# A change to a kernel

A Trainium2 kernel in raw Bass for eight cores. Each change is traced through the code before it is run; then its result is given, and at the end why.

## The inputs

From the reference program:

~~~python
D_MODEL = 1024
BATCH = 1
SEQ = 512
DEPTH = 1
HEAD_DIM = 64
ROPE_THETA = 10000.0
EPS = 1e-6
SWA_Q_HEADS = 8
SWA_KV_HEADS = 2
SWA_WINDOW = 128
SWA_BLOCK = 128
MOBA_HEADS = 8
MOBA_BLOCK = 256
MOBA_TOPK = 3
MOBA_Q_CHUNK = 16
GLA_HEADS = 4
GLA_DK = 64
GLA_DV = 128
GLA_GATE_RANK = 16
GLA_TAU = 16.0
GLA_CHUNK = 64
N_BRANCH = 3
SWA_WIDTH = SWA_Q_HEADS * HEAD_DIM
MOBA_WIDTH = MOBA_HEADS * HEAD_DIM
GLA_WIDTH = GLA_HEADS * GLA_DV
D_FF = -(-8 * D_MODEL // (3 * 256)) * 256
IN_SIZES = (
    SWA_Q_HEADS * HEAD_DIM, SWA_KV_HEADS * HEAD_DIM, SWA_KV_HEADS * HEAD_DIM,
    MOBA_HEADS * HEAD_DIM, MOBA_HEADS * HEAD_DIM, MOBA_HEADS * HEAD_DIM,
    GLA_HEADS * GLA_DK, GLA_HEADS * GLA_DK, GLA_HEADS * GLA_DV,
    GLA_GATE_RANK, GLA_HEADS * GLA_DV,
    N_BRANCH * D_MODEL,
)
D_IN = sum(IN_SIZES)
kernel_name = "hybrid_swa_moba_gla_block"
_drawn_inputs = setup_inputs
def setup_inputs(seed: int = 0) -> dict:
    key = jax.random.key(seed)
    ks = jax.random.split(key, 24)
    f32 = jnp.float32
    nrm = lambda k, shape, scale: jax.random.normal(k, shape, f32) * scale
    gain = lambda k, shape: 1.0 + 0.05 * jax.random.normal(k, shape, f32)
    return {
        "x": nrm(ks[0], (BATCH, SEQ, D_MODEL), 1.0),
        "positions": jnp.broadcast_to(jnp.arange(SEQ, dtype=jnp.int32), (BATCH, SEQ)),
        "attn_norm": gain(ks[1], (DEPTH, D_MODEL)),
        "w_in": nrm(ks[2], (DEPTH, D_MODEL, D_IN), D_MODEL ** -0.5),
        "swa_q_norm": gain(ks[3], (DEPTH, HEAD_DIM)),
        "swa_k_norm": gain(ks[4], (DEPTH, HEAD_DIM)),
        "swa_sinks": nrm(ks[5], (DEPTH, SWA_Q_HEADS), 0.5),
        "moba_q_norm": gain(ks[6], (DEPTH, HEAD_DIM)),
        "moba_k_norm": gain(ks[7], (DEPTH, HEAD_DIM)),
        "gla_w_alpha": nrm(ks[8], (DEPTH, GLA_GATE_RANK, GLA_HEADS * GLA_DK), GLA_GATE_RANK ** -0.5),
        "gla_b_alpha": nrm(ks[9], (DEPTH, GLA_HEADS * GLA_DK), 0.1),
        "gla_out_norm": gain(ks[10], (DEPTH, GLA_DV)),
        "w_branch_swa": nrm(ks[11], (DEPTH, SWA_WIDTH, D_MODEL), SWA_WIDTH ** -0.5),
        "w_branch_moba": nrm(ks[12], (DEPTH, MOBA_WIDTH, D_MODEL), MOBA_WIDTH ** -0.5),
        "w_branch_gla": nrm(ks[13], (DEPTH, GLA_WIDTH, D_MODEL), GLA_WIDTH ** -0.5),
        "w_out": nrm(ks[14], (DEPTH, D_MODEL, D_MODEL), D_MODEL ** -0.5),
        "ffn_norm": gain(ks[15], (DEPTH, D_MODEL)),
        "w_ffn_gate": nrm(ks[16], (DEPTH, D_MODEL, D_FF), D_MODEL ** -0.5),
        "w_ffn_up": nrm(ks[17], (DEPTH, D_MODEL, D_FF), D_MODEL ** -0.5),
        "w_ffn_down": nrm(ks[18], (DEPTH, D_FF, D_MODEL), D_FF ** -0.5),
    }
def setup_inputs(seed=0):
    import zlib
    import numpy as np
    out = dict(_drawn_inputs(seed))
    spreads = {}
    factors = {'swa_q_norm': 8.0,
     'swa_k_norm': 8.0,
     'swa_sinks': 200.0,
     'moba_q_norm': 8.0,
     'moba_k_norm': 8.0,
     'gla_b_alpha': 3.664,
     'gla_out_norm': 2.91}
    for name, (base, spread) in spreads.items():
        noise = np.random.default_rng([zlib.crc32(name.encode()), seed]).standard_normal(out[name].shape)
        drawn = base * np.exp(spread * noise) if base else spread * noise
        out[name] = __import__('jax').numpy.asarray(drawn.astype(out[name].dtype))
    for name, factor in factors.items():
        out[name] = (out[name] * factor).astype(out[name].dtype)
    return out
~~~

## The kernel

This version passes the check below. Parts that the changes do not touch are left out, as marked.

~~~python
from contextlib import ExitStack
import numpy as np
import concourse.bass as bass
from concourse import mybir
F32 = mybir.dt.float32
F32R = mybir.dt.float32r
BF16 = mybir.dt.bfloat16
I32 = mybir.dt.int32
ALU = mybir.AluOpType
ACT = mybir.ActivationFunctionType
AX_X = mybir.AxisListType.X
NCORES = 8
P = 128
D = 1024
S = 512
OWN = S // NCORES
T = S // P
K = D // P
HD = 64
HEADS = 8
KV = 2
PAIRS = HEADS // 2
GH, GDK, GDV = 4, 64, 128
GK = GH * GDK
RANK = 16
F = 2816
FH = F // 2
FK = F // P
WIN = 2 * P
EPS = 1e-6
NEG = -1e30
PAST = S - OWN
C_QA, C_KA, C_VA, C_QB, C_KB, C_VB = 0, 512, 640, 768, 1280, 1792
C_QG, C_KG, C_VG, C_LOW, C_R, C_GATE = 2304, 2560, 2816, 3328, 3344, 3856
KGA_W = GK + RANK
PANELS = [("kga", K, KGA_W, 4, 2), ("kb", K, 512, 4, 2), ("q", K, 1024, 0, 2), ("gate0", K, 1024, 0, 2),
# ... lines 37 to 40 left out
FW = [512, 512, FH - 1024]
# ... lines 42 to 44 left out
CHUNK = 8192
SLOTS = 11
MORE_SLOTS = [("rope", ("gate1", 2)), ("keys_T", ("gate1", 4)), ("linear_values", ("gate2", 4)), ("decays", ("gate2", 4)),
              ("first_rests", ("vb", 0)), ("first_rows", ("vb", 0)), ("last_rests", ("vb", K - 1)),
              ("last_rows", ("vb", K - 1)), ("probabilities", ("br2", 2))]
MORE_SLOT = {}
ALL_SLOTS = SLOTS
# ... lines 52 to 54 left out
CHUNKS = []
AT = {}
STEP = {}
DONE = {}
CHUNK_STEP = []
# ... lines 60 to 76 left out
STREAM = _off
KV_STEPS = [(name, k, w) for name, kt, w, blocks, _ in PANELS if blocks for k in range(kt)]
KV_AT = {(name, k): n for n, (name, k, w) in enumerate(KV_STEPS)}
HI_RING = 4
PLACE = []
AT_ONCE = -1
# ... lines 83 to 90 left out
    _s, _dep = _free.pop(0)
    _uses[_s] += 1
    PLACE.append((_s, _uses[_s], _dep))
XT_AFTER = {0: (1, 2), 1: (3, 4), 2: (5, 6), 3: (7,)}
WARM_UP = 8
COLS = [slice(0, 256), slice(256, 512)]
HALVES_ORDER = [0, 1, 4, 5, 2, 3, 6, 7]
SS_Q = T * HEADS
Q_FG, Q_GQ, Q_GKB, Q_GKA, Q_SINK, Q_GLAG, NQ = 0, 8, 72, 136, 200, 204, 205
def build_layer(nc, x_T, x_own, pos, attn_gain, small_in, w_alpha, key_bias, weights, out):
    ctx = ExitStack()
    with ctx:
        def sem(name):
            return ctx.enter_context(nc.semaphore(name))
        R_RING = 16512
        R_H = R_RING + SLOTS * CHUNK
        R_WHI = R_H + 2 * K * S * 4
        R_ROPE = R_WHI + HI_RING * 2048
        R_LA = R_ROPE + 8192
        R_KB = R_LA + 8192
        R_VG = R_KB + T * 512 * 4
        R_REST = R_VG + T * 512 * 4
        assert K * S * 2 == CHUNK
        def at(name, shape, dt, offset):
            return nc.alloc_sbuf_tensor_at(name, shape, dt, offset=offset)
        R_VB = R_REST
        R_KGA = R_VB + T * 512 * 4
        R_KT = R_KGA + T * GK * 4
# ... lines 119 to 133 left out
        ropa = at("ropa", [P, 2, HEADS, HD], F32, R_ROPE)
        ropb = at("ropb", [P, 2, HEADS, HD], F32, R_ROPE + 4096)
        kmask = at("kmask", [P, S], F32, R_LA)
        la = at("la", [P, T + 2, GK], F32, R_LA)
        sp = at("sp", [P, T, GK], F32, R_LA + 4096)
        ex = at("ex", [P, T, GK], F32, R_LA + 4096)
        ang = at("ang", [P, 3, T + 1, HD // 2], F32, R_LA + 4096)
        turns = at("turns", [P, T + 1, HD // 2], F32, R_LA + 4096 + 1920)
        invf = at("invf", [P, HD // 2], F32, R_LA + 4096 + 2560)
        xT = at("xT", [P, K, S], F32, R_KB)
        kb = at("kb", [P, T, HEADS, HD], F32, R_KB)
        vg = at("vg", [P, T, 512], F32, R_VG)
        off = [R_REST]
        def small(name, shape, dt=F32):
            n = 1
            for v in shape[1:]:
                n *= v
            t = at(name, shape, dt, off[0])
            off[0] += -(-n * (2 if dt == BF16 else 4) // 32) * 32
            return t
# ... lines 154 to 170 left out
        R_KAT = off[0]
        kaT = small("kaT", [P, WIN])
        yaT = at("yaT", [P, PAIRS, OWN], F32, R_KAT)
        R_QT = off[0]
# ... lines 175 to 178 left out
        hO = small("hO", [P, K, OWN])
# ... lines 180 to 184 left out
        R_LOW = off[0]
        alT = small("alT", [P, P])
        low = small("low", [P, T, 32])
        wal = small("wal", [P, GK])
        sr = at("sr", [P, 2 * GDV], F32, R_LOW)
        ycT = at("ycT", [P, GH, OWN], F32, R_LOW + 1024)
        R_CTK = off[0]
        ctk = small("ctk", [P, T, HD])
        stk = small("stk", [P, T, HD])
        tg2 = at("tg2", [P, 512], F32, R_CTK)
        cta = small("cta", [P, 2, HD])
        sta = small("sta", [P, 2, HD])
        ctq = small("ctq", [P, HD])
        stq = small("stq", [P, HD])
        gcol = small("gcol", [P, K])
        posi = small("posi", [P, T + 1], I32)
        posf = small("posf", [P, T + 1])
        sm = small("sm", [P, NQ])
        mask_m = small("mask_m", [P, S], BF16)
        mask_w = small("mask_w", [P, WIN], BF16)
        ident = small("ident", [P, P])
# ... lines 206 to 208 left out
        ones = small("ones", [P, P])
# ... lines 210 to 218 left out
        rr = small("rr", [P, 9])
# ... lines 220 to 225 left out
        qn = qf[:, :].rearrange("p (h d) -> p h d", d=HD)
        PS = ctx.enter_context(nc.psum_tensor("PS", [P, 8, 512], F32))
        w_landed = [sem(f"w_landed{s}") for s in range(ALL_SLOTS)]
        xT_landed = [sem(f"xT_landed{n}") for n in range(K)]
        gain_landed, pos_landed, small_landed = sem("gain_landed"), sem("pos_landed"), sem("small_landed")
        r_ready, r2_ready = sem("r_ready"), sem("r2_ready")
        bias_landed, own_landed = sem("bias_landed"), sem("own_landed")
        out_landed = [sem(f"out_landed{n}") for n in range(2)]
        pe_steps = sem("pe_steps")
        hi_done, lo_done = sem("hi_done"), sem("lo_done")
        act_seq, dve_seq, pool_seq = sem("act_seq"), sem("dve_seq"), sem("pool_seq")
        consts, freqs, ones_set = sem("consts"), sem("freqs"), sem("ones_set")
# ... lines 238 to 265 left out
        BANK = {"q": 0, "gate0": 1, "gate1": 0, "rqg": 4, "gate2": 0, "br0": 4, "br2": 3, "br1": 7, "out": 3,
                "fg0": 4, "fu0": 5, "fg1": 6, "fu1": 7, "fg2": 0, "fu2": 1, "down": 4}
        KV_BANK = {"kga": (0, 1, 2, 3), "kb": (4, 5, 6, 7), "kva": (0, 0), "vg": (6, 7, 1, 5), "vb": (6, 7, 1, 5)}
        PM_BANK = (6, 7, 1, 5)
        PMT_BANK = (3, 0, 2, 4)
        PW_BANK = (2, 3)
        T_BANK = (2, 0)
        BANK2 = {"br1": 5, "out": 6}
        def rows_of(i, h):
            half = h if i < 2 else 1 - h
            return slice(half * OWN, (half + 1) * OWN)
        def slot_of(name, k, c0, c1):
            chunk, first = AT[name, k]
            return ring[PLACE[chunk][0]][:, first + c0:first + c1]
        def lo_of(name, k, w):
            chunk, first = AT[name, k]
            return ring_lo[PLACE[chunk][0]][:, first:first + w]
        def landed(engine, name, k):
            chunk, first = AT[name, k]
            if first == 0:
                s, use, _ = PLACE[chunk]
                engine.wait_ge(w_landed[s], 16 * use)
        @block.sync
        def _(sp_):
            def load_xT(k):
                sp_.dma_start(xT[:, k, :], x_T[k, :, :]).then_inc(xT_landed[k], 16)
            load_xT(0)
            for i, (first, cols) in enumerate(CHUNKS):
                s, use, dep = PLACE[i]
                if dep != AT_ONCE:
                    sp_.wait_ge(pe_steps, CHUNK_STEP[dep])
                if dep == AT["vb", 0][0] and PLACE[i - 1][2] != dep:
                    sp_.dma_start(x_ab[:, :], x_own).then_inc(own_landed, 16)
                src = bass.AP(weights.tensor, first, [[cols, P], [1, cols]])
                sp_.dma_start(ring[s][:, 0:cols], src).then_inc(w_landed[s], 16)
                for k in XT_AFTER.get(i, ()):
                    load_xT(k)
                if i == 5:
                    sp_.dma_start(sm[:, :], small_in).then_inc(small_landed, 16)
                    sp_.dma_start(wal[:, :], w_alpha).then_inc(small_landed, 16)
            for n, c in enumerate(COLS):
                sp_.wait_ge(y_final, n + 1)
                sp_.dma_start(out[:, c], x_ab[:, c]).then_inc(out_landed[n], 16)
            for n in range(2):
                sp_.wait_ge(out_landed[n], 16)
        @block.gpsimd
        def _(pool):
            G = nc.gpsimd
            seq = [0]
            def link(ins):
                seq[0] += 1
                ins.then_inc(pool_seq, 1)
                pool.wait_ge(pool_seq, seq[0])
            def keep(tile, op, base, step, mult, fill):
                n = tile.shape[1]
                return G.affine_select(out=tile, in_=tile, compare_op=op, fill=fill, base=base,
                                       pattern=[[step, n]], channel_multiplier=mult)
            link(G.memset(ident[:, :], 0.0))
            keep(ident[:, :], ALU.not_equal, 0, -1, 1, 1.0).then_inc(consts, 1)
            after, own, past = raw_m[:, 0, :], raw_m[:, 1, :], raw_m[:, 3, :]
            G.memset(raw_m[:, 0:3, :], 1.0)
            G.memset(ctri[:, :], 1.0)
            G.memset(past, 0.0)
            G.memset(am[:, :, :], 0.0)
            link(G.memset(fold[:, :], 0.0))
            keep(after, ALU.is_gt, 0, -1, 1, 0.0)
            keep(own[:, 0:OWN], ALU.is_gt, 0, -1, 1, 0.0)
            keep(own[:, OWN:P], ALU.is_ge, OWN, 1, -1, 0.0)
            for d in (0, OWN, -OWN):
                link(keep(fold[:, :], ALU.not_equal, d, -1, 1, 1.0))
            link(G.memset(past[0:OWN, :], 1.0))
            link(G.memset(own[OWN:P, 0:OWN], 0.0))
            link(G.memset(own[0:OWN, OWN:P], 0.0))
            for h in range(2):
                link(keep(ctri[h * OWN:(h + 1) * OWN, :], ALU.is_ge, 0, 1, -1, 0.0))
            link(G.tensor_copy(identb[:, :], ident[:, :]))
            for n, m in enumerate((after_m, own_m, ones_r, past_m)):
                G.tensor_copy(m[:, :], raw_m[:, n, :])
            G.tensor_copy(cmask[:, :], ctri[:, :]).then_inc(consts, 1)
            pool.wait_ge(consts, 2)
            pool.wait_ge(bias_landed, 16)
            for h in range(2):
                rows = slice(h * OWN, (h + 1) * OWN)
                link(keep(kmask[rows, PAST:S], ALU.is_ge, 0, -1, 1, NEG))
            link(G.tensor_copy(mask_m[:, :], kmask[:, :]))
            for h in range(2):
                rows = slice(h * OWN, (h + 1) * OWN)
                link(keep(kmask[rows, S - WIN:S], ALU.is_gt, S - WIN - PAST + P, 1, -1, NEG))
            G.tensor_copy(mask_w[:, :], kmask[:, S - WIN:S]).then_inc(consts, 1)
        @block.scalar
        def _(act):
            A = nc.scalar.activation
            seq = [0]
            def link(ins):
                seq[0] += 1
                ins.then_inc(act_seq, 1)
                act.wait_ge(act_seq, seq[0])
            act.dma_start(gcol[:, :], attn_gain).then_inc(gain_landed, 16)
            act.dma_start(posi[:, :], pos).then_inc(pos_landed, 16)
            act.dma_start(kmask[:, :], key_bias.to_broadcast([P, S])).then_inc(bias_landed, 16)
            def round_hi(ns):
                for n in ns:
                    name, k, w = KV_STEPS[n]
                    landed(act, name, k)
                    if n >= HI_RING:
                        act.wait_ge(pe_steps, STEP[KV_STEPS[n - HI_RING][:2]])
                    A(whi[n % HI_RING][:, 0:w], slot_of(name, k, 0, w), ACT.Copy).then_inc(hi_done, 1)
            def steps(name):
                return range(KV_AT[name, 0], KV_AT[name, 0] + K)
            act.wait_ge(gain_landed, 16)
            for k in range(K):
                act.wait_ge(xT_landed[k], 16)
                A(hT_h[:, k, :], xT[:, k, :], ACT.Copy, scale=gcol[:, k:k + 1]).then_inc(hT_hi, 1)
                round_hi(steps("kga")[k:k + 1])
            for k in range(K):
                if k % 2 == 0:
                    round_hi(steps("kb")[k // 2:k // 2 + 1])
                sq = sq_a[:, k, :] if k < K // 2 else sq_b[:, k - K // 2, :]
                A(sq, xT[:, k, :], ACT.Square).then_inc(x_squared, 1)
            act.wait_ge(ang_ready, 1)
            A(ang[:, 0:2, :, :], ang[:, 0:2, :, :], ACT.Sin).then_inc(sin_done, 1)
# ... lines 387 to 389 left out
            for t in range(T):
                act.wait_ge(pe_steps, DONE["kb", t])
                A(kb[:, t, :, :], PS[:, KV_BANK["kb"][t], :].rearrange("p (h d) -> p h d", d=HD), ACT.Copy,
                  scale=rr[:, t:t + 1])
                A(kb_sq[:, t, :], PS[:, KV_BANK["kb"][t], :], ACT.Square, scale=rr[:, t:t + 1]).then_inc(kb_out, 1)
            round_hi(steps("kva")[:4])
            act.wait_ge(pe_steps, DONE["q", 0])
            A(qf[:, :], PS[:, 0, :], ACT.Copy, scale=rr[:, 4:5]).then_inc(q_out, 1)
            act.wait_ge(z_read, 1)
            last = A(sp[:, :, :], PS[:, 4:8, 0:GK], ACT.Abs)
            link(last)
            link(A(sp[:, :, :], sp[:, :, :], ACT.Exp, scale=-1.0))
            A(sp[:, :, :], sp[:, :, :], ACT.Ln, bias=1.0).then_inc(soft_done, 1)
            round_hi(steps("kva")[4:])
            act.wait_ge(la_ready, 1)
            A(la_h[:, :, :], la[:, :, :], ACT.Copy).then_inc(la_rounded, 1)
            def gate(b):
                act.wait_ge(pe_steps, DONE[f"gate{b}", 0])
                A(tg[b], PS[:, BANK[f"gate{b}"], :], ACT.Tanh, scale=rr[:, 5:6]).then_inc(gate_out, 1)
            gate(0)
            act.wait_ge(pe_steps, DONE["kva", 1])
            for t in range(2):
                A(kva[:, t, :], PS[:, 0, t * 2 * P:(t + 1) * 2 * P], ACT.Copy,
                  scale=rr[:, T - 2 + t:T - 1 + t]).then_inc(kva_out, 1)
            round_hi(steps("vg")[:4])
            act.wait_ge(pe_steps, DONE["rqg", 0])
            A(sr[:, :], PS[:, 4, 0:2 * GDV], ACT.Tanh, scale=rr[:, 5:6]).then_inc(r_tanh, 1)
            act.wait_ge(sums_done, 1)
            A(qex[0:OWN, :], PS[0:OWN, 5, 0:2 * GDK], ACT.Exp, scale=1 / 16).then_inc(qdecay_out, 1)
# ... lines 419 to 421 left out
            A(ex[0:OWN, 3, :], PS[0:OWN, 3, GK:2 * GK], ACT.Exp, scale=1 / 16)
            A(ex[OWN:P, 3, :], PS[OWN:P, 3, GK:2 * GK], ACT.Exp, scale=-1 / 16).then_inc(decay_done, 1)
            round_hi(steps("vg")[4:])
            for i in range(PAIRS):
                act.wait_ge(kT_T, i + 1)
                A(kT[:, i, :], PS[:, 2 + i % 2, :], ACT.Copy).then_inc(kT_out, 1)
            act.wait_ge(qT_T, 1)
            A(qT[:, :, :], PS[:, 0, :].rearrange("p (i n) -> p i n", i=PAIRS), ACT.Copy).then_inc(qT_out, 1)
            for t in range(T):
                act.wait_ge(pe_steps, DONE["vg", t])
                A(vg[:, t, :], PS[:, KV_BANK["vg"][t], :], ACT.Copy, scale=rr[:, t:t + 1]).then_inc(vg_out, 1)
            act.wait_ge(kdec_ready, 1)
            act.wait_ge(vg_out, T)
            A(vgo[:, :, :], vg[OWN:P, T - 1, :].rearrange("p (i e v) -> p i e v", e=2, v=GDV)[:, :, 0, :],
              ACT.Copy).then_inc(vgo_out, 1)
            round_hi(steps("vb")[:4])
            for n, i in enumerate((0, 2, 1, 3)):
# ... lines 439 to 466 left out
            for i in (0, 2):
                act.wait_ge(pm_T, i + 1)
                A(pmT[:, i, :, :], PS[:, PMT_BANK[i], :].rearrange("p (t n) -> p t n", t=T), ACT.Copy).then_inc(pm_out, 1)
            for t in range(T):
                act.wait_ge(pe_steps, DONE["vb", t])
                A(vb[:, t, :, :], PS[:, KV_BANK["vb"][t], :].rearrange("p (h d) -> p h d", d=HD), ACT.Copy,
                  scale=rr[:, t:t + 1]).then_inc(vb_out, 1)
            for n in range(2):
                act.wait_ge(m_T, n + 1)
                rows = PS[:, T_BANK[n], 0:4 * OWN].rearrange("p (k h n) -> p k h n", h=2, n=OWN)
                for half in range(2):
                    k = 4 * half + 2 * n
                    A(mT[:, k:k + 2, :], rows[:, :, half, :], ACT.Copy, scale=0.5).then_inc(m_out, 1)
            act.wait_ge(x2_ready, 2)
            A(th[:, :], x_ab[:, :], ACT.Square, accum_out=ss[:, 0:1]).then_inc(x2_sq, 1)
            act.wait_ge(r2_ready, 1)
            for g in range(3):
                act.wait_ge(pe_steps, DONE[f"fg{g}", 0])
                if g:
                    act.wait_ge(f_half, g)
                A(th[:, 0:FW[g]], PS[:, BANK[f"fg{g}"], 0:FW[g]], ACT.Tanh, scale=rr[:, 7:8]).then_inc(f_tanh, 1)
        @block.vector
        def _(dve):
            V = nc.vector
            seq = [0]
            def link(ins):
                seq[0] += 1
                ins.then_inc(dve_seq, 1)
                dve.wait_ge(dve_seq, seq[0])
            FACTOR = 64 / 9
            def mean_square(rows, a, n, scale):
                link(V.tensor_scalar(rv[rows, a:n], ss[rows, a:n], FACTOR * scale, FACTOR * EPS, ALU.mult, ALU.add))
            def rsqrt(rows, a, n):
                v, y, u = rv[rows, a:n], ry[rows, a:n], ru[rows, a:n]
                link(V.tensor_scalar(y.bitcast(I32), v.bitcast(I32), 1, None, ALU.logical_shift_right))
                link(V.tensor_scalar(y.bitcast(I32), y.bitcast(I32), -1.0, float(0x5F3759DF), ALU.mult, ALU.add))
                link(V.tensor_tensor(u, y, y, ALU.mult))
                link(V.scalar_tensor_tensor(u, u, -0.5, v, ALU.mult, ALU.mult))
                link(V.scalar_tensor_tensor(y, u, 1.5, y, ALU.add, ALU.mult))
                link(V.tensor_tensor(u, y, y, ALU.mult))
                link(V.tensor_tensor(u, u, v, ALU.mult))
                link(V.scalar_tensor_tensor(u, u, -10 / 3, u, ALU.add, ALU.mult))
                link(V.scalar_tensor_tensor(y, u, 5.0, y, ALU.add, ALU.mult))
            every = slice(0, P)
            half = HD // 2
            V.memset(ones[:, :], 1.0).then_inc(ones_set, 1)
            V.memset(low[:, :, :], 1.0)
            for n in range(half):
                last = V.memset(invf[:, n:n + 1], float(np.float32(10000.0) ** np.float32(-2.0 * n / HD)))
            last.then_inc(freqs, 1)
            def split_lo(ns):
                for n in ns:
                    name, k, w = KV_STEPS[n]
                    dve.wait_ge(hi_done, n + 1)
                    V.tensor_tensor(lo_of(name, k, w), slot_of(name, k, 0, w), whi[n % HI_RING][:, 0:w].bitcast(F32),
                                    ALU.subtract).then_inc(lo_done, 1)
            def steps(name):
                return range(KV_AT[name, 0], KV_AT[name, 0] + K)
            def angles():
                dve.wait_ge(pos_landed, 16)
                dve.wait_ge(freqs, 1)
                link(V.tensor_copy(posf[:, :], posi[:, :]))
                a0 = ang[:, 2, :, :]
                full = [P, T + 1, half]
                link(V.tensor_tensor(a0, posf[:, :].unsqueeze(2).to_broadcast(full),
                                     invf[:, :].unsqueeze(1).to_broadcast(full), ALU.mult))
                magic = 1.5 * 2.0 ** 23
                two_pi = 2.0 * np.pi
                c1 = 6.28125
                c2 = float(np.float32(np.round((two_pi - c1) * 2 ** 22) / 2 ** 22))
                c3 = float(np.float32(two_pi - c1 - c2))
                for n, (turn, shift) in enumerate(((0.25, np.pi / 2), (0.0, 0.0))):
                    r, q = ang[:, n, :, :], turns[:, :, :]
                    link(V.tensor_scalar(q, a0, 1.0 / two_pi, turn, ALU.mult, ALU.add))
                    link(V.tensor_scalar(q, q, magic, None, ALU.add))
                    link(V.tensor_scalar(q, q, magic, None, ALU.subtract))
                    link(V.scalar_tensor_tensor(r, q, -c1, a0, ALU.mult, ALU.add))
                    link(V.scalar_tensor_tensor(r, q, -c2, r, ALU.mult, ALU.add))
                    link(V.scalar_tensor_tensor(r, q, -c3, r, ALU.mult, ALU.add))
                    link(V.tensor_scalar(r, r, float(shift), 3.1415925, ALU.add, ALU.min))
                    last = V.tensor_scalar(r, r, -3.1415925, None, ALU.max)
                    last.then_inc(ang_ready, 1) if n else link(last)
                    split_lo(steps("kb")[2 + n:3 + n])
            def tables():
                dve.wait_ge(small_landed, 32)
                dve.wait_ge(sin_done, 1)
                link(V.tensor_scalar(sm[:, Q_GQ:Q_GQ + HD], sm[:, Q_GQ:Q_GQ + HD], HD ** -0.5, None, ALU.mult))
                V.tensor_scalar(nsink[:, :], sm[:, Q_SINK:Q_SINK + PAIRS], -1.0, None, ALU.mult)
                V.tensor_scalar(sm[:, Q_GLAG:Q_GLAG + 1], sm[:, Q_GLAG:Q_GLAG + 1], 0.5, None, ALU.mult)
                for ct, st_, g, rows in ((ctk[:, :, :], stk[:, :, :], Q_GKB, slice(0, T)),
                                         (cta[:, :, :], sta[:, :, :], Q_GKA, slice(T - 2, T)),
                                         (ctq[:, :].unsqueeze(1), stq[:, :].unsqueeze(1), Q_GQ, slice(T, T + 1))):
                    n = rows.stop - rows.start
                    for h0 in (0, half):
                        gain = sm[:, g + h0:g + h0 + half].unsqueeze(1).to_broadcast([P, n, half])
                        V.tensor_tensor(ct[:, :, h0:h0 + half], ang[:, 0, rows, :], gain, ALU.mult)
                        last = V.tensor_tensor(st_[:, :, h0:h0 + half], ang[:, 1, rows, :], gain, ALU.mult)
                    link(last)
                    last = V.tensor_scalar(st_[:, :, half:HD], st_[:, :, half:HD], -1.0, None, ALU.mult)
                    last.then_inc(tables_done, 1) if g == Q_GQ else link(last)
                dve.wait_ge(tables_done, 1)
            def rope(xs, a, b, ct, st_, n, heads, done, at_=0):
                full = [P, n, heads, HD]
                rs = ry[:, at_:at_ + n * heads].rearrange("p (t h) -> p t h", t=n).unsqueeze(3).to_broadcast(full)
                link(V.tensor_tensor(xs, xs, rs, ALU.mult))
                V.tensor_tensor(a, xs, ct.unsqueeze(2).to_broadcast(full), ALU.mult)
                link(V.tensor_tensor(b, xs, st_.unsqueeze(2).to_broadcast(full), ALU.mult))
                V.tensor_tensor(xs[:, :, :, 0:half], a[:, :, :, 0:half], b[:, :, :, half:HD], ALU.add)
                V.tensor_tensor(xs[:, :, :, half:HD], a[:, :, :, half:HD], b[:, :, :, 0:half],
                                ALU.add).then_inc(done, 1)
            dve.wait_ge(gain_landed, 16)
            for k in range(K):
                dve.wait_ge(hT_hi, k + 1)
                V.scalar_tensor_tensor(hT_l[:, k, :], xT[:, k, :], gcol[:, k:k + 1], hT_h[:, k, :].bitcast(F32),
                                       ALU.mult, ALU.subtract).then_inc(hT_lo, 1)
                split_lo(steps("kga")[k:k + 1])
            V.tensor_tensor(hO[:, :, :], xT[:, :, PAST:S], gcol[:, :].unsqueeze(2).to_broadcast([P, K, OWN]),
                            ALU.mult).then_inc(hO_ready, 1)
            split_lo(steps("kb")[0:2])
            angles()
# ... lines 587 to 596 left out
            V.tensor_scalar(rr[:, 5:6], ry[:, T:T + 1], 0.5, None, ALU.mult)
            V.tensor_scalar(rr[:, 6:7], ry[:, T:T + 1], GDK ** -0.5, None, ALU.mult).then_inc(r_ready, 1)
            dve.wait_ge(r_ready, 1)
            for t in range(T):
                dve.wait_ge(pe_steps, DONE["kga", t])
                V.tensor_scalar(kga[:, t, :], PS[:, t, 0:GK], rr[:, t:t + 1], None, ALU.mult).then_inc(kga_out, 1)
            V.tensor_tensor(low[:, :, 32 - RANK:], PS[:, 0:T, GK:KGA_W],
                            rr[:, 0:T].unsqueeze(2).to_broadcast([P, T, RANK]), ALU.mult).then_inc(kga_out, 1)
            tables()
            dve.wait_ge(low_T, 1)
# ... lines 607 to 612 left out
            dve.wait_ge(z_done, 1)
            V.tensor_scalar(la[:, 0:T, :], PS[:, 4:8, 0:GK], 0.0, None, ALU.min).then_inc(z_read, 1)
            dve.wait_ge(q_out, 1)
            link(V.tensor_tensor(ropa[:, 0, :, :], qn, qn, ALU.mult))
# ... lines 617 to 628 left out
            def rope_keys(n):
                t0 = 2 * n
                rope(kb[:, t0:t0 + 2, :, :], ropa[:, :, :, :], ropb[:, :, :, :], ctk[:, t0:t0 + 2, :],
                     stk[:, t0:t0 + 2, :], 2, HEADS, kb_roped, HEADS * t0)
                dve.wait_ge(kb_roped, n + 1)
# ... lines 634 to 708 left out
            def half_whole(name, n):
                if n == 0:
                    dve.wait_ge(half_done[name], 1)
                    return PS[:, BANK[name], 0:256]
                dve.wait_ge(pe_steps, DONE[name, 0])
                return PS[:, BANK2[name], 0:256]
# ... lines 715 to 753 left out
        def _(pe):
# ... lines 755 to 763 left out
                    def product(j, part):
                        rows = slice(blocks[j] * P, (blocks[j] + 1) * P)
                        c0 = j * w if shared else 0
                        weights_ = lo_of(name, k, w) if part == 2 else whi[n % HI_RING][:, 0:w]
                        return mm(PS[:, KV_BANK[name][j], c0:c0 + w], (hT_l if part == 1 else hT_h)[:, k, rows], weights_,
                                  start=k == 0 and part == 0 and not (shared and j), stop=k == K - 1 and part == 2,
                                  skip_group_check=shared)
                    def wait_for(part):
                        if part == 0:
                            pe.wait_ge(hi_done, n + 1)
                            if rows_hi:
                                pe.wait_ge(rows_hi, k + 1)
                        if part == 1 and rows_lo:
                            pe.wait_ge(rows_lo, k + 1)
                        if part == 2:
                            pe.wait_ge(lo_done, n + 1)
# ... lines 780 to 797 left out
            def pair_panel(name, rowsT, free=None, kt=K, ready=None, ks=None):
                w = next(p[2] for p in PANELS if p[0] == name)
                a = w // 2
                for k in ks or range(kt):
                    landed(pe, name, k)
                    if k == 0 and free:
                        free()
                    if ready:
                        ready(k)
                    lhs = rowsT[:, k, :]
                    mm(PS[0:OWN, BANK[name], 0:a], lhs, slot_of(name, k, 0, a), start=k == 0, stop=k == kt - 1)
                    mm(PS[OWN:P, BANK[name], 0:a], lhs, slot_of(name, k, a, w), start=k == 0,
                       stop=k == kt - 1).then_inc(pe_steps, 1)
            def half_panel(name, rowsT, n, ks, kt=K, ready=None):
                for k in ks:
# ... lines 813 to 821 left out
                    elif k == kt - 1:
                        last.then_inc(half_done[name], 1)
            pe.wait_ge(ones_set, 1)
            for _ in range(WARM_UP):
                mm(PS[:, 7, 0:P], ones[:, :], ones[:, :], start=True, stop=True)
            kv_panel("kga", range(T), rows_hi=hT_hi, rows_lo=hT_lo)
            def sums_of_squares(k):
                if k != 5:
                    return
                pe.wait_ge(sq_added, 1)
                for t in range(T):
                    mm(PS[:, 0, KGA_W + t:KGA_W + t + 1], sq_a[:, 0, t * P:(t + 1) * P], ones[:, 0:1], start=True,
                       stop=True)
                for h in range(2):
                    last = mm(PS[h * OWN:(h + 1) * OWN, 0, KGA_W + T:KGA_W + T + 1], sq_a[:, 0, PAST:S], ones[:, 0:1],
                              start=True, stop=True)
                last.then_inc(x_sums, 1)
# ... lines 839 to 842 left out
            pe.wait_ge(hO_ready, 1)
            pair_panel("q", hO)
            pe.wait_ge(low_out, 1)
            pe.wait_ge(small_landed, 32)
            pe.wait_ge(kb_out, T)
            for t in range(T):
                r = slice(32 * t, 32 * t + 32)
# ... lines 850 to 852 left out
            kv_panel("kva", (T - 2, T - 1), lambda j: pe.wait_ge(q_out, 1))
            pair_panel("rqg", hO, free=lambda: pe.wait_ge(soft_done, 1))
            pe.wait_ge(la_split, 1)
            for t, terms in enumerate([[(after_m, 0), (ones_r, T + 1)], [(after_m, 1), (ones_r, T)],
# ... lines 857 to 863 left out
            def keys_T(pairs):
                pe.wait_ge(kb_roped, 2)
                for i in pairs:
                    if i < 2:
                        pe.wait_ge(decay_done, 1)
                    else:
                        pe.wait_ge(kT_out, i - 1)
                    for t in range(T):
                        last = tr(PS[:, 2 + i % 2, t * P:(t + 1) * P], kb[:, t, 2 * i:2 * i + 2, :]
                                  .rearrange("p h d -> p (h d)"), ident[:, :])
                    last.then_inc(kT_T, 1)
            def queries_T():
                pe.wait_ge(q_roped, 1)
                pe.wait_ge(kva_out, 2)
                for i in range(PAIRS):
                    last = tr(PS[:, 0, i * P:(i + 1) * P], qf[:, i * P:(i + 1) * P], ident[:, :])
                last.then_inc(qT_T, 1)
            def beside_linear_values(k):
                if k == 4:
                    keys_T((0, 1))
                if k == 5:
                    keys_T((2, 3))
                if k == 6:
                    queries_T()
            def linear_values_free(j):
                if j == 2:
                    pe.wait_ge(gate_out, 1)
                if j == 3:
                    pe.wait_ge(qdecay_out, 1)
            kv_panel("vg", range(T), linear_values_free, beside_linear_values)
            pair_panel("gate1", hO, free=lambda: pe.wait_ge(qT_out, 1), ks=range(0, 2))
            pe.wait_ge(r_read, 1)
            pe.wait_ge(ka_roped, 1)
# ... lines 897 to 918 left out
            def window(i):
                return PS[:, PW_BANK[i // 2], (i % 2) * WIN:(i % 2 + 1) * WIN]
# ... lines 921 to 973 left out
            def probabilities_T(i):
                pe.wait_ge(m_probs, i + 1)
                for t in range(T):
                    last = tr(PS[:, PMT_BANK[i], t * P:(t + 1) * P], pm[:, i, t * P:(t + 1) * P], ident[:, :])
                last.then_inc(pm_T, 1)
# ... lines 979 to 1009 left out
            def rows_T(src, bank, n, c0=0, first=0):
                for j in range(first, n):
                    last = tr(PS[:, bank, j * P:(j + 1) * P], src[:, c0 + j * P:c0 + (j + 1) * P], ident[:, :])
                return last
            def merged_T(n):
                pe.wait_ge(merged, n + 1)
                rows_T(mrg, T_BANK[n], 2, 256 * n).then_inc(m_T, 1)
            def second_T(n):
                pe.wait_ge(x2_ready, n + 1)
                rows_T(x_ab, T_BANK[n], 2, 256 * n).then_inc(h2_T, 1)
# ... lines 1020 to 1035 left out
            def hidden_T(g):
                pe.wait_ge(f_ready, g + 1)
                if g == 2:
                    pe.wait_ge(f_out, 1)
                rows_T(act_f, 2 + g % 2, FW[g] // P, 512 * g).then_inc(f_T, 1)
            def second_ready(k):
                if k == 0:
                    pe.wait_ge(h2_out, 2)
                if k == 1:
                    second_T(1)
                if k == 4:
                    pe.wait_ge(h2_out, 4)
            pair_panel("fg0", hO_halves, ready=second_ready)
            pe.wait_ge(x2_sq, 1)
            mm(PS[:, 1, 0:1], fold[:, :], ss[:, 0:1], start=True, stop=True).then_inc(x2_sum, 1)
            pair_panel("fu0", hO_halves)
            pair_panel("fg1", hO_halves)
# ... lines 1053 to 1057 left out
            def hidden_ready(k):
                if k == 0:
                    pe.wait_ge(f_out, 1)
                if k == 8:
                    hidden_T(2)
                    pe.wait_ge(f_out, 2)
                if k == 16:
                    pe.wait_ge(f_out, 3)
            pair_panel("down", OrderedRows(aT, DOWN_ORDER), kt=FK, ready=hidden_ready)
class OrderedRows:
    def __init__(self, tile, order):
        self.tile, self.order = tile, order
    def __getitem__(self, key):
        return self.tile[key[0], self.order[key[1]], key[2]]
DOWN_ORDER = [h * 11 + j for g in (range(0, 4), range(4, 8), range(8, 11)) for h in range(2) for j in g]
def head_order(w):
    return w.reshape(-1, 2, PAIRS, HD).transpose(0, 2, 1, 3).reshape(-1, HEADS * HD)
# ... lines 1075 to 1103 left out
def build_program():
    nc = bass.Bass("TRN2", target_bir_lowering=False)
    def arg(name, shape, dt=F32, kind="ExternalInput"):
        return nc.dram_tensor(name, shape, dt, kind=kind).ap()
    build_layer(nc, arg("in_x_T", [K, P, S]), arg("in_x_own", [P, 512]),
                arg("in_pos", [P, T + 1], I32), arg("in_attn_gain", [P, K]), arg("in_small", [P, NQ]),
                arg("in_w_alpha", [P, GK]),
                arg("in_key_bias", [1, S]), arg("in_weights", [STREAM]), arg("out", [P, 512], kind="ExternalOutput"))
    return nc
def kernel(x, positions, attn_norm, w_in, swa_q_norm, swa_k_norm, swa_sinks, moba_q_norm, moba_k_norm,
           gla_w_alpha, gla_b_alpha, gla_out_norm, w_branch_swa, w_branch_moba, w_branch_gla, w_out,
           ffn_norm, w_ffn_gate, w_ffn_up, w_ffn_down):
    from concourse.bass_utils import run_bass_kernel_spmd
    a = lambda v: np.ascontiguousarray(np.asarray(v))
    rows = lambda v, n: np.repeat(a(v).reshape(1, -1), n, 0)
    x, positions = a(x)[0], a(positions)[0]
    weights = stream(a(w_in)[0], [a(w_branch_swa)[0], a(w_branch_moba)[0], a(w_branch_gla)[0]], a(w_out)[0],
                     a(w_ffn_gate)[0], a(w_ffn_up)[0], a(w_ffn_down)[0])
    halves = lambda v: np.repeat(a(v).reshape(2, -1), OWN, 0)
    sinks = halves(swa_sinks)
    sinks[:, 2:] = sinks[::-1, 2:]
    packed = np.concatenate([
        a(ffn_norm).reshape(K, P).T, np.concatenate([rows(swa_q_norm, OWN), rows(moba_q_norm, OWN)], 0),
        rows(moba_k_norm, P), rows(swa_k_norm, P), sinks, a(gla_out_norm).reshape(P, 1)], 1)
    w_alpha = np.zeros((T, 32, GK), np.float32)
    w_alpha[:, 0] = a(gla_b_alpha)[0]
    w_alpha[:, 32 - RANK:] = a(gla_w_alpha)[0]
    w_alpha = w_alpha.reshape(P, GK)
    x_padded = np.concatenate([np.zeros((PAST, D), x.dtype), x], 0)
    pos_padded = np.concatenate([np.zeros((PAST,), positions.dtype), positions], 0)
    maps = []
    for c in range(NCORES):
        own = slice(c * OWN, (c + 1) * OWN)
        seen = slice(c * OWN, c * OWN + S)
        pos = np.concatenate([pos_padded[seen].reshape(T, P), np.tile(positions[own], 2).reshape(1, P)], 0)
        bias = np.zeros((1, S), np.float32)
        bias[0, 0:PAST - c * OWN] = NEG
        maps.append({
            "in_x_T": a(x_padded[seen].T.reshape(K, P, S)),
            "in_x_own": a(x[own].reshape(OWN, 2, 512).transpose(1, 0, 2).reshape(P, 512)),
            "in_pos": a(pos.T), "in_attn_gain": a(a(attn_norm).reshape(K, P).T), "in_small": packed,
            "in_w_alpha": w_alpha, "in_key_bias": bias, "in_weights": weights})
    res = run_bass_kernel_spmd(build_program(), maps, core_ids=list(range(NCORES)))
    out = np.empty((1, S, D), np.float32)
    for c in range(NCORES):
        out[0, c * OWN:(c + 1) * OWN] = res.results[c]["out"].reshape(2, OWN, 512).transpose(1, 0, 2).reshape(OWN, D)
    return out
~~~

## The check

Each version is built for the chip and then run in the instruction-level simulator with its race detector on. The run must end, and the outputs must be finite and agree with the reference within bounds. A version can fail by a data race, a semaphore race, a deadlock, NaN or inf, wrong values, a read of memory that it has not written, or a refusal by the build. The simulator fills memory that was never written with NaN and refuses most reads of bytes that still belong to an earlier tile.

## Change 1, to the kernel above

~~~diff
--- before.py
+++ after.py
@@ -91,13 +91,15 @@
     _s, _dep = _free.pop(0)
     _uses[_s] += 1
     PLACE.append((_s, _uses[_s], _dep))
-XT_AFTER = {0: (1, 2), 1: (3, 4), 2: (5, 6), 3: (7,)}
-WARM_UP = 8
+HEAD = 16
+X_PIECES = [(0, 1), (1, 3), (3, 5), (5, 8)]
+X_PIECE = {k: n for n, (a, b) in enumerate(X_PIECES) for k in range(a, b)}
+WARM_UP = 10
 COLS = [slice(0, 256), slice(256, 512)]
 HALVES_ORDER = [0, 1, 4, 5, 2, 3, 6, 7]
 SS_Q = T * HEADS
-Q_FG, Q_GQ, Q_GKB, Q_GKA, Q_SINK, Q_GLAG, NQ = 0, 8, 72, 136, 200, 204, 205
-def build_layer(nc, x_T, x_own, pos, attn_gain, small_in, w_alpha, key_bias, weights, out):
+Q_FG, Q_GQ, Q_GKB, Q_GKA, Q_SINK, Q_GLAG, NS = 0, 8, 72, 136, 200, 204, 208
+def build_layer(nc, x_head, x_T, x_own, small_in, weights, out):
     ctx = ExitStack()
     with ctx:
         def sem(name):
@@ -134,13 +136,16 @@
         ropa = at("ropa", [P, 2, HEADS, HD], F32, R_ROPE)
         ropb = at("ropb", [P, 2, HEADS, HD], F32, R_ROPE + 4096)
         kmask = at("kmask", [P, S], F32, R_LA)
+        column = at("column", [P, S], F32, R_LA + 2048)
         la = at("la", [P, T + 2, GK], F32, R_LA)
         sp = at("sp", [P, T, GK], F32, R_LA + 4096)
         ex = at("ex", [P, T, GK], F32, R_LA + 4096)
         ang = at("ang", [P, 3, T + 1, HD // 2], F32, R_LA + 4096)
         turns = at("turns", [P, T + 1, HD // 2], F32, R_LA + 4096 + 1920)
         invf = at("invf", [P, HD // 2], F32, R_LA + 4096 + 2560)
-        xT = at("xT", [P, K, S], F32, R_KB)
+        x_all = at("x_all", [P, HEAD + K * S], F32, R_KB - HEAD * 4)
+        xT = x_all[:, HEAD:].rearrange("p (k s) -> p k s", k=K)
+        gcol, posi, unseen = x_all[:, 0:K], x_all[:, K:K + T + 1].bitcast(I32), x_all[:, K + T + 1:K + T + 2]
         kb = at("kb", [P, T, HEADS, HD], F32, R_KB)
         vg = at("vg", [P, T, 512], F32, R_VG)
         off = [R_REST]
@@ -185,9 +190,8 @@
         R_LOW = off[0]
         alT = small("alT", [P, P])
         low = small("low", [P, T, 32])
-        wal = small("wal", [P, GK])
+        ycT = small("ycT", [P, GH, OWN])
         sr = at("sr", [P, 2 * GDV], F32, R_LOW)
-        ycT = at("ycT", [P, GH, OWN], F32, R_LOW + 1024)
         R_CTK = off[0]
         ctk = small("ctk", [P, T, HD])
         stk = small("stk", [P, T, HD])
@@ -196,10 +200,9 @@
         sta = small("sta", [P, 2, HD])
         ctq = small("ctq", [P, HD])
         stq = small("stq", [P, HD])
-        gcol = small("gcol", [P, K])
-        posi = small("posi", [P, T + 1], I32)
         posf = small("posf", [P, T + 1])
-        sm = small("sm", [P, NQ])
+        smalls = small("smalls", [P, NS + GK])
+        sm, wal = smalls[:, 0:NS], smalls[:, NS:NS + GK]
         mask_m = small("mask_m", [P, S], BF16)
         mask_w = small("mask_w", [P, WIN], BF16)
         ident = small("ident", [P, P])
@@ -226,10 +229,10 @@
         qn = qf[:, :].rearrange("p (h d) -> p h d", d=HD)
         PS = ctx.enter_context(nc.psum_tensor("PS", [P, 8, 512], F32))
         w_landed = [sem(f"w_landed{s}") for s in range(ALL_SLOTS)]
-        xT_landed = [sem(f"xT_landed{n}") for n in range(K)]
-        gain_landed, pos_landed, small_landed = sem("gain_landed"), sem("pos_landed"), sem("small_landed")
+        xT_landed = [sem(f"xT_landed{n}") for n in range(len(X_PIECES))]
+        small_landed = sem("small_landed")
         r_ready, r2_ready = sem("r_ready"), sem("r2_ready")
-        bias_landed, own_landed = sem("bias_landed"), sem("own_landed")
+        own_landed = sem("own_landed")
         out_landed = [sem(f"out_landed{n}") for n in range(2)]
         pe_steps = sem("pe_steps")
         hi_done, lo_done = sem("hi_done"), sem("lo_done")
@@ -287,8 +290,13 @@
                 engine.wait_ge(w_landed[s], 16 * use)
         @block.sync
         def _(sp_):
-            def load_xT(k):
-                sp_.dma_start(xT[:, k, :], x_T[k, :, :]).then_inc(xT_landed[k], 16)
+            def load_xT(n):
+                k0, k1 = X_PIECES[n]
+                if n == 0:
+                    sp_.dma_start(x_all[:, 0:HEAD + S], x_head).then_inc(xT_landed[n], 16)
+                else:
+                    src = bass.AP(x_T.tensor, (k0 - 1) * P * S, [[(k1 - k0) * S, P], [1, (k1 - k0) * S]])
+                    sp_.dma_start(xT[:, k0:k1, :].rearrange("p k s -> p (k s)"), src).then_inc(xT_landed[n], 16)
             load_xT(0)
             for i, (first, cols) in enumerate(CHUNKS):
                 s, use, dep = PLACE[i]
@@ -298,11 +306,10 @@
                     sp_.dma_start(x_ab[:, :], x_own).then_inc(own_landed, 16)
                 src = bass.AP(weights.tensor, first, [[cols, P], [1, cols]])
                 sp_.dma_start(ring[s][:, 0:cols], src).then_inc(w_landed[s], 16)
-                for k in XT_AFTER.get(i, ()):
-                    load_xT(k)
-                if i == 5:
-                    sp_.dma_start(sm[:, :], small_in).then_inc(small_landed, 16)
-                    sp_.dma_start(wal[:, :], w_alpha).then_inc(small_landed, 16)
+                if i + 1 < len(X_PIECES):
+                    load_xT(i + 1)
+                if i == 4:
+                    sp_.dma_start(smalls[:, :], small_in).then_inc(small_landed, 16)
             for n, c in enumerate(COLS):
                 sp_.wait_ge(y_final, n + 1)
                 sp_.dma_start(out[:, c], x_ab[:, c]).then_inc(out_landed[n], 16)
@@ -321,6 +328,7 @@
                 return G.affine_select(out=tile, in_=tile, compare_op=op, fill=fill, base=base,
                                        pattern=[[step, n]], channel_multiplier=mult)
             link(G.memset(ident[:, :], 0.0))
+            G.iota(column[:, :], pattern=[[1, S]], base=0, channel_multiplier=0, allow_small_or_imprecise_dtypes=True)
             keep(ident[:, :], ALU.not_equal, 0, -1, 1, 1.0).then_inc(consts, 1)
             after, own, past = raw_m[:, 0, :], raw_m[:, 1, :], raw_m[:, 3, :]
             G.memset(raw_m[:, 0:3, :], 1.0)
@@ -343,7 +351,8 @@
                 G.tensor_copy(m[:, :], raw_m[:, n, :])
             G.tensor_copy(cmask[:, :], ctri[:, :]).then_inc(consts, 1)
             pool.wait_ge(consts, 2)
-            pool.wait_ge(bias_landed, 16)
+            pool.wait_ge(xT_landed[0], 16)
+            link(G.tensor_scalar(kmask[:, :], column[:, :], unseen, NEG, ALU.is_lt, ALU.mult))
             for h in range(2):
                 rows = slice(h * OWN, (h + 1) * OWN)
                 link(keep(kmask[rows, PAST:S], ALU.is_ge, 0, -1, 1, NEG))
@@ -360,9 +369,6 @@
                 seq[0] += 1
                 ins.then_inc(act_seq, 1)
                 act.wait_ge(act_seq, seq[0])
-            act.dma_start(gcol[:, :], attn_gain).then_inc(gain_landed, 16)
-            act.dma_start(posi[:, :], pos).then_inc(pos_landed, 16)
-            act.dma_start(kmask[:, :], key_bias.to_broadcast([P, S])).then_inc(bias_landed, 16)
             def round_hi(ns):
                 for n in ns:
                     name, k, w = KV_STEPS[n]
@@ -372,9 +378,10 @@
                     A(whi[n % HI_RING][:, 0:w], slot_of(name, k, 0, w), ACT.Copy).then_inc(hi_done, 1)
             def steps(name):
                 return range(KV_AT[name, 0], KV_AT[name, 0] + K)
-            act.wait_ge(gain_landed, 16)
+            act.wait_ge(ones_set, 1)
+            A(rr[:, 7:8], ones[:, 0:1], ACT.Copy)
             for k in range(K):
-                act.wait_ge(xT_landed[k], 16)
+                act.wait_ge(xT_landed[X_PIECE[k]], 16)
                 A(hT_h[:, k, :], xT[:, k, :], ACT.Copy, scale=gcol[:, k:k + 1]).then_inc(hT_hi, 1)
                 round_hi(steps("kga")[k:k + 1])
             for k in range(K):
@@ -523,9 +530,9 @@
             def steps(name):
                 return range(KV_AT[name, 0], KV_AT[name, 0] + K)
             def angles():
-                dve.wait_ge(pos_landed, 16)
+                dve.wait_ge(xT_landed[0], 16)
                 dve.wait_ge(freqs, 1)
-                link(V.tensor_copy(posf[:, :], posi[:, :]))
+                link(V.tensor_copy(posf[:, :], posi))
                 a0 = ang[:, 2, :, :]
                 full = [P, T + 1, half]
                 link(V.tensor_tensor(a0, posf[:, :].unsqueeze(2).to_broadcast(full),
@@ -548,7 +555,7 @@
                     last.then_inc(ang_ready, 1) if n else link(last)
                     split_lo(steps("kb")[2 + n:3 + n])
             def tables():
-                dve.wait_ge(small_landed, 32)
+                dve.wait_ge(small_landed, 16)
                 dve.wait_ge(sin_done, 1)
                 link(V.tensor_scalar(sm[:, Q_GQ:Q_GQ + HD], sm[:, Q_GQ:Q_GQ + HD], HD ** -0.5, None, ALU.mult))
                 V.tensor_scalar(nsink[:, :], sm[:, Q_SINK:Q_SINK + PAIRS], -1.0, None, ALU.mult)
@@ -574,13 +581,12 @@
                 V.tensor_tensor(xs[:, :, :, 0:half], a[:, :, :, 0:half], b[:, :, :, half:HD], ALU.add)
                 V.tensor_tensor(xs[:, :, :, half:HD], a[:, :, :, half:HD], b[:, :, :, 0:half],
                                 ALU.add).then_inc(done, 1)
-            dve.wait_ge(gain_landed, 16)
             for k in range(K):
                 dve.wait_ge(hT_hi, k + 1)
                 V.scalar_tensor_tensor(hT_l[:, k, :], xT[:, k, :], gcol[:, k:k + 1], hT_h[:, k, :].bitcast(F32),
                                        ALU.mult, ALU.subtract).then_inc(hT_lo, 1)
                 split_lo(steps("kga")[k:k + 1])
-            V.tensor_tensor(hO[:, :, :], xT[:, :, PAST:S], gcol[:, :].unsqueeze(2).to_broadcast([P, K, OWN]),
+            V.tensor_tensor(hO[:, :, :], xT[:, :, PAST:S], gcol.unsqueeze(2).to_broadcast([P, K, OWN]),
                             ALU.mult).then_inc(hO_ready, 1)
             split_lo(steps("kb")[0:2])
             angles()
@@ -843,7 +849,7 @@
             pe.wait_ge(hO_ready, 1)
             pair_panel("q", hO)
             pe.wait_ge(low_out, 1)
-            pe.wait_ge(small_landed, 32)
+            pe.wait_ge(small_landed, 16)
             pe.wait_ge(kb_out, T)
             for t in range(T):
                 r = slice(32 * t, 32 * t + 32)
@@ -1105,10 +1111,8 @@
     nc = bass.Bass("TRN2", target_bir_lowering=False)
     def arg(name, shape, dt=F32, kind="ExternalInput"):
         return nc.dram_tensor(name, shape, dt, kind=kind).ap()
-    build_layer(nc, arg("in_x_T", [K, P, S]), arg("in_x_own", [P, 512]),
-                arg("in_pos", [P, T + 1], I32), arg("in_attn_gain", [P, K]), arg("in_small", [P, NQ]),
-                arg("in_w_alpha", [P, GK]),
-                arg("in_key_bias", [1, S]), arg("in_weights", [STREAM]), arg("out", [P, 512], kind="ExternalOutput"))
+    build_layer(nc, arg("in_x_head", [P, HEAD + S]), arg("in_x_T", [(K - 1) * P * S]), arg("in_x_own", [P, 512]),
+                arg("in_small", [P, NS + GK]), arg("in_weights", [STREAM]), arg("out", [P, 512], kind="ExternalOutput"))
     return nc
 def kernel(x, positions, attn_norm, w_in, swa_q_norm, swa_k_norm, swa_sinks, moba_q_norm, moba_k_norm,
            gla_w_alpha, gla_b_alpha, gla_out_norm, w_branch_swa, w_branch_moba, w_branch_gla, w_out,
@@ -1124,7 +1128,8 @@
     sinks[:, 2:] = sinks[::-1, 2:]
     packed = np.concatenate([
         a(ffn_norm).reshape(K, P).T, np.concatenate([rows(swa_q_norm, OWN), rows(moba_q_norm, OWN)], 0),
-        rows(moba_k_norm, P), rows(swa_k_norm, P), sinks, a(gla_out_norm).reshape(P, 1)], 1)
+        rows(moba_k_norm, P), rows(swa_k_norm, P), sinks, a(gla_out_norm).reshape(P, 1),
+        np.zeros((P, 3), np.float32)], 1)
     w_alpha = np.zeros((T, 32, GK), np.float32)
     w_alpha[:, 0] = a(gla_b_alpha)[0]
     w_alpha[:, 32 - RANK:] = a(gla_w_alpha)[0]
@@ -1136,13 +1141,14 @@
         own = slice(c * OWN, (c + 1) * OWN)
         seen = slice(c * OWN, c * OWN + S)
         pos = np.concatenate([pos_padded[seen].reshape(T, P), np.tile(positions[own], 2).reshape(1, P)], 0)
-        bias = np.zeros((1, S), np.float32)
-        bias[0, 0:PAST - c * OWN] = NEG
+        x_T = x_padded[seen].T.reshape(K, P, S)
+        head = np.concatenate([a(attn_norm).reshape(K, P).T, a(pos.T).astype(np.int32).view(np.float32),
+                               np.full((P, HEAD - K - T - 1), PAST - c * OWN, np.float32), x_T[0]], 1)
+        pieces = [x_T[k0:k1].transpose(1, 0, 2).reshape(-1) for k0, k1 in X_PIECES[1:]]
         maps.append({
-            "in_x_T": a(x_padded[seen].T.reshape(K, P, S)),
+            "in_x_head": a(head), "in_x_T": np.concatenate(pieces),
             "in_x_own": a(x[own].reshape(OWN, 2, 512).transpose(1, 0, 2).reshape(P, 512)),
-            "in_pos": a(pos.T), "in_attn_gain": a(a(attn_norm).reshape(K, P).T), "in_small": packed,
-            "in_w_alpha": w_alpha, "in_key_bias": bias, "in_weights": weights})
+            "in_small": np.concatenate([packed, w_alpha], 1), "in_weights": weights})
     res = run_bass_kernel_spmd(build_program(), maps, core_ids=list(range(NCORES)))
     out = np.empty((1, S, D), np.float32)
     for c in range(NCORES):
~~~

### Trace

1. The hunks in order.
 - Constants: `XT_AFTER` gives way to `HEAD`, `X_PIECES`, `X_PIECE`; `WARM_UP` 8→10; `NQ`=205→`NS`=208; the signature loses four arguments and gains `x_head`.
 - Tiles: `column` at R_LA+2048; `x_all` at R_KB-64 with views `xT`, `gcol`, `posi`, `unseen`; `ycT` becomes its own small; `smalls` holds `sm` and `wal`.
 - Semaphores: four `xT_landed`; `gain_landed`, `pos_landed`, `bias_landed` go.
 - Sync: piecewise x loads, one `smalls` DMA.
 - Pool: `iota` into `column`, a `tensor_scalar` that makes `kmask`.
 - ACT: three DMAs removed; a one-column Copy into `rr[:, 7:8]`; new waits.
 - DVE and PE: changed waits, `posi`/`gcol` as views.
 - Host: repacked inputs.

2. Addresses. R_H = 16512+90112 = 106624; R_WHI = 139392; R_ROPE = 147584; R_LA = 155776; R_KB = 163968; R_VG = 172160; R_REST = 180352. `x_all` is (16+4096)·4 = 16448 bytes from 163904, ending at 180352 = R_REST. So `xT` keeps its old address, and the 64-byte head lies at R_LA+8128..8192.

3. Does a live tile share those 64 bytes? `la` takes R_LA+0..6144, `ang` 4096..6016, `turns` 6016..6656, `invf` 6656..6784: none touches 8128. `sp` and `ex` take 4096..8192, so they do. The first printed write is ACT's `A(sp[:, :, :], PS[:, 4:8, 0:GK], ACT.Abs)`, after `act.wait_ge(z_read, 1)`. DVE increments `z_read` with the write of `la`, later in its queue than the `gcol` reads (`hT_l`, `hO`) and the `posi` read in `angles()`. ACT's own `gcol` reads are earlier on ACT and increment `hT_hi`, which DVE waits for before it increments `z_read`. Pool's reader remains.

4. Is Pool's read of `unseen` done before `sp` lands on it? `kmask` at R_LA+0..2048 is under `la[:, 0:T, :]`, which covers 0..4096. The DVE write of `la` therefore already had to follow Pool's last read of `kmask`, the copy into `mask_w` with the third `consts` increment. The wait itself is among the lines left out (607–612 or nearby). The `unseen` read comes before that copy in Pool's order and is linked, so whatever order holds for `kmask` holds for `unseen`, and then for `sp` through `z_read`. The same order protects `column` at 2048..4096. `column` shares no bytes with `ang` or `kmask`.

5. Could another tile damage `column` between `iota` and its read? The printed R_LA tiles do not write there earlier than `la`; the addresses of `raw_m`, `ctri` and `fold` are in omitted tile lines, so nothing is claimed about them. `iota` is unlinked, but many linked Pool instructions follow, and `pool.wait_ge(consts, 2)` follows `cmask`'s copy. A partition always belongs to the same Q7 core and the reader uses the same partitions, so the Trainium skill's cross-core hazard does not arise.

6. New Pool arithmetic: `G.tensor_scalar(kmask, column, unseen, NEG, ALU.is_lt, ALU.mult)`. All operands are SBUF, the pointer scalar is fp32 [P,1] and the other an immediate. Core 0: `unseen` = 448, columns 0..447 give 1·(-1e30), column 448 gives 0·(-1e30) = -0.0. Core 3: 256. Core 7: 0, no column. The old `bias[0, 0:PAST - c * OWN] = NEG` marks the same columns; -0.0 as an additive mask equals 0. The scalar's bytes are covered by `pool.wait_ge(xT_landed[0], 16)`.

7. Head contents. Host widths: 8 gains, 5 positions, HEAD-K-T-1 = 3 copies of the bound, 512 of `x_T[0]`: 528 = HEAD+S. Device views: `gcol` 0:8, `posi` 8:13, `unseen` 13:14, matching. Positions go as int32 bits viewed as float32; the DMA is float32 to float32 without a cast, and `.bitcast(I32)` restores them before `tensor_copy`.

8. x pieces by hand. n=1: offset 0, pitch 1024, `xT[:, 1:3]`. n=2: (3-1)·P·S, `xT[:, 3:5]`. n=3: (5-1)·P·S, pitch 1536, `xT[:, 5:8]`. The host concatenates 2+2+3 blocks, each [P, blocks, S] flattened: 7·P·S in total, matching the argument. The sync loop issues pieces 1, 2, 3 after chunks 0, 1, 2. ACT waits on pieces 0,1,1,2,2,3,3,3 for k=0..7; each semaphore has one DMA and reaches 16 once.

9. Removed waits. ACT's `gain_landed` is covered at k=0 by `xT_landed[0]`. DVE's is covered because `dve.wait_ge(hT_hi, k + 1)` follows an ACT instruction that waited for that same DMA; `xT` reached DVE this way already. `angles()` waits on `xT_landed[0]` directly. `bias_landed` has no writer left to guard.

10. `small_landed`: one DMA, waits of 16 in `tables()` and on PE before `wal`. `packed` is 8+64+64+64+4+1+3 = 208 columns, plus 256 = 464, the width of `smalls`. DVE's in-place scaling stays in `sm` columns, so PE's `wal` bytes are not touched.

11. `ycT` was at R_LOW+1024 over `wal`; `alT` and `low` take 512 bytes each, so the new `ycT` has the same address, with no tile beneath it. `sr` still ends at R_LOW+1024. Growth: 1856-832-32-32 = 960 bytes. The total cannot be formed with small tiles left out, so a space refusal cannot be fully excluded.

12. ACT's early Copy into `rr[:, 7:8]`: `ones` is guarded by `ones_set`, incremented by DVE's first instruction, so no cycle. The real value of that column serves the FFN tanh after `r2_ready`. DVE reaches any `rr` write only after `hT_hi` reached 8, and ACT is FIFO, so the dummy write lands first and is overwritten.

13. `WARM_UP` = 10 only adds matmuls to bank 7 without increments; they precede everything on PE. `pe_steps` counts are untouched.

14. Weighing: no printed access is left unordered, and widths, offsets and counts match. The riskiest new access is the head inside `sp`'s last 64 bytes, closed by `act.wait_ge(z_read, 1)`. Residual risk lies in omitted tile addresses and the 960 bytes. The forecast is a pass.

Verdict before the run: it passes the check (chance of passing: 84 in 100).

### Result

The version passed the check. It also gave the right result on a Trainium2 chip.

## Why change 1 passed

A near version read memory that it had not written, or went out of bounds:

~~~text
RuntimeError: Attempt to read data for sbuf tensor xT_106 (id: 69) accessed memory that's potentially conflicting with
  - head_107 (line 117, 
~~~

From that version to this one (the hunks that bear on the fault; 3 others are left out):

~~~diff
--- before.py
+++ after.py
@@ -144,9 +144,7 @@
         turns = at("turns", [P, T + 1, HD // 2], F32, R_LA + 4096 + 1920)
         invf = at("invf", [P, HD // 2], F32, R_LA + 4096 + 2560)
-        xT = at("xT", [P, K, S], F32, R_KB)
-        head = at("head", [P, HEAD + S], F32, R_KB - HEAD * 4)
-        gcol = at("gcol", [P, K], F32, R_KB - HEAD * 4)
-        posi = at("posi", [P, HEAD - K], I32, R_KB - HEAD * 4 + 4 * K)
-        unseen = head[:, K + T + 1:K + T + 2]
+        x_all = at("x_all", [P, HEAD + K * S], F32, R_KB - HEAD * 4)
+        xT = x_all[:, HEAD:].rearrange("p (k s) -> p k s", k=K)
+        gcol, posi, unseen = x_all[:, 0:K], x_all[:, K:K + T + 1].bitcast(I32), x_all[:, K + T + 1:K + T + 2]
         kb = at("kb", [P, T, HEADS, HD], F32, R_KB)
         vg = at("vg", [P, T, 512], F32, R_VG)
@@ -204,7 +202,6 @@
         stq = small("stq", [P, HD])
         posf = small("posf", [P, T + 1])
-        smalls = at("smalls", [P, NS + GK], F32, off[0])
-        sm = small("sm", [P, NS])
-        wal = small("wal", [P, GK])
+        smalls = small("smalls", [P, NS + GK])
+        sm, wal = smalls[:, 0:NS], smalls[:, NS:NS + GK]
         mask_m = small("mask_m", [P, S], BF16)
         mask_w = small("mask_w", [P, WIN], BF16)
@@ -297,5 +294,5 @@
                 k0, k1 = X_PIECES[n]
                 if n == 0:
-                    sp_.dma_start(head[:, :], x_head).then_inc(xT_landed[n], 16)
+                    sp_.dma_start(x_all[:, 0:HEAD + S], x_head).then_inc(xT_landed[n], 16)
                 else:
                     src = bass.AP(x_T.tensor, (k0 - 1) * P * S, [[(k1 - k0) * S, P], [1, (k1 - k0) * S]])
~~~

The change packs gain, positions, the bound and the first slice of x into one transfer, so a single DMA writes bytes that are read under several names. The place that could break is the reading of those bytes under a tensor other than the one written.

The near version declared `head`, `gcol`, `posi` and `xT` as separate `at(...)` tensors over overlapping bytes. Its DMA wrote `head[:, :]`: 64 bytes of header, then 2048 bytes that are also `xT[:, 0, :]`. The message refuses a read of `xT_106` as conflicting with `head_107`. The reading instruction is not named; likely it is ACT's `A(hT_h[:, k, :], xT[:, k, :], ...)` at k = 0.

The rule comes from the check's statement and the message: most reads of bytes that still belong to another tile are refused, even at the right address. `x_all = at("x_all", [P, HEAD + K * S], F32, R_KB - HEAD * 4)` keeps it. `xT`, `gcol`, `posi` and `unseen` are slices of the tensor that `x_all[:, 0:HEAD + S]` is loaded into, and `.bitcast(I32)` changes only the type.

`smalls`, with `sm` and `wal` as slices, removes the same pattern. The refusal concerns names, not values; no run of the near version on a chip is shown.

The trace in hindsight. Step 7 checked the field widths (8 + 5 + 3 + 512 = 528) and step 2 the addresses, but neither said why one tensor is needed; step 14 put the main risk at `sp`'s last 64 bytes, not at the names. Step 5 is false in "A partition always belongs to the same Q7 core": cores count from the operand's start, so partition 64 is core 4 from start 0 and core 0 from start 64. `column` is written and read from start 0, so its conclusion stands. Step 4 rested on a left-out wait, step 5 on left-out addresses and step 11 on an unformed total; the pass and the right result on the chip show no failure from any of them.

To carry over. When transfers are merged so that one DMA fills bytes read under several names, check that every reader's name is a slice of the tensor the DMA writes, not a second allocation at the same address.
